# A change to a kernel

A Trainium2 kernel in Tile. Each change is traced through the code before it is run; then its result is given, and at the end why.

## The inputs

From the reference program:

~~~python
D_MODEL = 2048
BATCH = 1
SEQ = 1024
DEPTH = 1
D_MIX = D_MODEL
D_ATTN = D_MIX // 2
D_POOL = D_MIX - D_ATTN
HEAD_DIM = 128
N_HEADS = D_ATTN // HEAD_DIM
ROPE_DIM = HEAD_DIM // 4
ROPE_THETA = 500000.0
DILATED_PATTERNS = ((128, 1), (512, 4), (2048, 16))
POOL_WINDOWS = (2, 4, 8, 16)
N_POOL_GROUPS = len(POOL_WINDOWS)
POOL_GROUP_DIM = D_POOL // N_POOL_GROUPS
D_IN = 3 * D_ATTN + D_POOL + D_MIX
LN_EPS = 1e-5
DEEPNORM_ALPHA = (2.0 * DEPTH) ** 0.25
DEEPNORM_BETA = (8.0 * DEPTH) ** -0.25
kernel_name = "hybrid_dilated_attn_pool_deepnorm"
_drawn_inputs = setup_inputs
def setup_inputs(seed: int = 0) -> dict:
    key = jax.random.key(seed)
    ks = jax.random.split(key, 8)
    x = jax.random.normal(ks[0], (BATCH, SEQ, D_MODEL), jnp.float32)
    w_in = jax.random.normal(ks[1], (DEPTH, D_MODEL, D_IN), jnp.float32) * D_MODEL ** -0.5
    w_pool = jax.random.normal(ks[2], (DEPTH, N_POOL_GROUPS, POOL_GROUP_DIM, POOL_GROUP_DIM), jnp.float32) * POOL_GROUP_DIM ** -0.5
    pool_scale = 1.0 + 0.02 * jax.random.normal(ks[3], (DEPTH, D_POOL), jnp.float32)
    w_out = jax.random.normal(ks[4], (DEPTH, D_MIX, D_MODEL), jnp.float32) * (D_MIX ** -0.5) * DEEPNORM_BETA
    ln_gain = 1.0 + 0.02 * jax.random.normal(ks[5], (DEPTH, D_MODEL), jnp.float32)
    ln_bias = 0.02 * jax.random.normal(ks[6], (DEPTH, D_MODEL), jnp.float32)
    return {"x": x, "w_in": w_in, "w_pool": w_pool, "pool_scale": pool_scale,
            "w_out": w_out, "ln_gain": ln_gain, "ln_bias": ln_bias}
def setup_inputs(seed=0):
    import zlib
    import numpy as np
    out = dict(_drawn_inputs(seed))
    spreads = {}
    factors = {}
    for name, (base, spread) in spreads.items():
        noise = np.random.default_rng([zlib.crc32(name.encode()), seed]).standard_normal(out[name].shape)
        drawn = base * np.exp(spread * noise) if base else spread * noise
        out[name] = __import__('jax').numpy.asarray(drawn.astype(out[name].dtype))
    for name, factor in factors.items():
        out[name] = (out[name] * factor).astype(out[name].dtype)
    return out
~~~

## The kernel

This version passes the check below.

~~~python
import math
from collections import deque
from contextlib import ExitStack
import concourse.bass as bass
import concourse.tile as tile
from concourse import mybir
from concourse._compat import with_exitstack
F32 = mybir.dt.float32
F32R = mybir.dt.float32r
AF = mybir.ActivationFunctionType
ALU = mybir.AluOpType
PSUM = bass.MemoryType.PSUM
DRAM = bass.MemoryType.DRAM
P = 128
S = 1024
D = 2048
KC = D // P
NH = 8
NG = 4
WINDOWS = (2, 4, 8, 16)
PAD = 16
SCALE = 128.0 ** -0.5
ALPHA = 2.0 ** 0.25
EPS = 1e-5
Q0, K0, V0, U0, G0 = 0, 8, 16, 24, 32
class Background:
    def __init__(self, rate):
        self.steps = deque()
        self.rate = rate
        self.credit = 0.0
    def add(self, fn, tag=None):
        self.steps.append((fn, tag))
    def tick(self):
        if not self.steps:
            self.credit = 0.0
            return
        self.credit += self.rate
        while self.credit >= 1.0 and self.steps:
            self.credit -= 1.0
            self.steps.popleft()[0]()
    def drain(self, tag=None):
        if tag is not None and all(t != tag for _, t in self.steps):
            return
        while self.steps:
            fn, t = self.steps.popleft()
            fn()
            if tag is not None and t == tag:
                return
@with_exitstack
def kernel_body(
    ctx: ExitStack,
    tc: tile.TileContext,
    x_t: bass.AP,
    x_n: bass.AP,
    w_in: bass.AP,
    w_pool: bass.AP,
    pool_scale: bass.AP,
    w_out: bass.AP,
    ln_gain: bass.AP,
    ln_bias: bass.AP,
    ident_in: bass.AP,
    mask_in: bass.AP,
    rope_in: bass.AP,
    cor_in: bass.AP,
    out: bass.AP,
):
    nc = tc.nc
    PE, DVE, ACT, POOL, SP = nc.tensor, nc.vector, nc.scalar, nc.gpsimd, nc.sync
    big = ctx.enter_context(tc.tile_pool(name="big", bufs=1))
    wp = ctx.enter_context(tc.tile_pool(name="wp", bufs=3))
    dram = ctx.enter_context(tc.tile_pool(name="dram", bufs=1, space=DRAM))
    ctx.enter_context(tc.manual_schedule())
    y_d = [dram.tile([P, S], F32, name=f"y_d{c}") for c in range(KC)]
    gp_d = [dram.tile([P, S], F32, name=f"gp_d{c}") for c in range(4)]
    def split(hi, lo, src):
        ACT.activation(hi, src, AF.Copy)
        DVE.tensor_tensor(out=lo, in0=src, in1=hi, op=ALU.subtract)
    class Pieces:
        def __init__(self, sources, ahead):
            self.sources = sources
            self.ahead = ahead
            self.raw = deque()
            self.ready = deque()
            self.loaded = 0
            self.made = 0
        def load(self):
            if self.loaded < len(self.sources):
                t = wp.tile([P, 512], F32, name="w_raw")
                SP.dma_start(t, self.sources[self.loaded])
                self.raw.append(t)
                self.loaded += 1
        def split(self):
            if self.made < len(self.sources):
                t = self.raw.popleft()
                hi = wp.tile([P, 512], F32R, name="w_hi")
                lo = wp.tile([P, 512], F32R, name="w_lo")
                split(hi, lo, t)
                self.ready.append((hi, lo))
                self.made += 1
                self.load()
        def start(self):
            for _ in range(self.ahead + 1):
                self.load()
        def take(self):
            while self.made < len(self.sources) and len(self.ready) < self.ahead:
                self.split()
            return self.ready.popleft()
    front = ExitStack()
    at = front.enter_context(tc.tile_pool(name="at", bufs=1))
    ps = front.enter_context(tc.tile_pool(name="ps", bufs=1, space=PSUM))
    rounds = [[V0, Q0], [K0]]
    kinds = {}
    for h in range(NH):
        kinds[Q0 + h] = ("q", h)
        kinds[K0 + h] = ("k", h)
        kinds[V0 + h] = ("v", h)
        kinds[G0 + h] = ("g", h)
        kinds[U0 + h] = ("u", h)
        kinds[G0 + NH + h] = ("p", h)
    rounds = [[G0, Q0], [V0], [K0]]
    for h in range(1, NH):
        rounds += [[G0 + h], [Q0 + h], [V0 + h], [K0 + h]]
    rounds += [[G0 + NH + c] for c in range(4)]
    rounds += [[U0 + c] for c in range(4)]
    for g in (2, 3):
        rounds += [[U0 + 2 * g], [U0 + 2 * g + 1], [G0 + NH + 2 * g], [G0 + NH + 2 * g + 1]]
    order = []
    for r in rounds:
        for pc in range(4):
            for blk in r:
                order.append((blk, pc))
    pieces = Pieces([w_in[blk, pc] for blk, pc in order], 2)
    xh, xl = [None] * KC, [None] * KC
    x_raw = deque()
    def x_load(kc):
        t = at.tile([P, S], F32, name="p_t", bufs=3)
        SP.dma_start(t, x_t[kc])
        x_raw.append(t)
    def x_split(kc):
        t = x_raw.popleft()
        xh[kc] = big.tile([P, S], F32R, name=f"h{kc}")
        xl[kc] = big.tile([P, S], F32R, name=f"l{kc}")
        split(xh[kc], xl[kc], t)
    ident = at.tile([P, P], F32, name="ident")
    mask = at.tile([P, S], F32, name="mask")
    rope = at.tile([32, 2, S], F32, name="rope")
    cor = at.tile([P, NG, PAD], F32, name="cor")
    pscale = at.tile([P, 8], F32, name="pscale")
    def small(name):
        return at.tile([P, 1], F32, name=name, bufs=4)
    bg = Background(0.62)
    heads = {}
    gates = {}
    def qk_evac(ps_t, which, h):
        hi = at.tile([P, S], F32R, name=f"{which}_hi")
        lo = at.tile([P, S], F32R, name=f"{which}_lo")
        heads[which, h] = (hi, lo)
        swap = [(i + 16) % 32 for i in range(32)]
        for f in range(2):
            c = slice(f * 512, f * 512 + 512)
            r = at.tile([32, 512], F32, name="rot")
            DVE.stream_shuffle(r, ps_t[0:32, c], swap)
            DVE.tensor_tensor(out=ps_t[0:32, c], in0=ps_t[0:32, c], in1=rope[:, 0, c], op=ALU.mult)
            DVE.tensor_tensor(out=r, in0=r, in1=rope[:, 1, c], op=ALU.mult)
            DVE.tensor_tensor(out=ps_t[0:32, c], in0=ps_t[0:32, c], in1=r, op=ALU.add)
            split(hi[:, c], lo[:, c], ps_t[:, c])
    def v_evac(ps_t, h):
        vt = at.tile([P, S], F32, name="p_t", bufs=3)
        ACT.activation(vt, ps_t, AF.Copy)
        hi = at.tile([P, 8, P], F32R, name="v_hi")
        lo = at.tile([P, 8, P], F32R, name="v_lo")
        heads["v", h] = (hi, lo)
        def turn(f):
            t = ps.tile([P, 4, P], F32, name="t_ps")
            for j in range(4):
                PE.transpose(t[:, j, :], vt[:, (4 * f + j) * P:(4 * f + j + 1) * P], ident)
            split(hi[:, 4 * f:4 * f + 4, :], lo[:, 4 * f:4 * f + 4, :], t)
        bg.add(lambda: turn(0))
        bg.add(lambda: turn(1), ("v", h))
    def attention(h):
        st = {}
        def scores(b):
            qh, ql = heads["q", h]
            kh, kl = heads["k", h]
            n = (b + 1) * P
            off = S - n
            cuts = [(0, n)] if n <= 512 else [(0, 512), (512, n)] if n != 640 else [(0, 384), (384, 640)]
            pt = at.tile([P, S], F32, name="p_t", bufs=3)
            mx = []
            qs = slice(b * P, b * P + P)
            for i, (c0, c1) in enumerate(cuts):
                s = ps.tile([P, 512], F32, name="s_ps", bufs=2)
                w = c1 - c0
                for j, (a, k) in enumerate(((qh, kh), (qh, kl), (ql, kh))):
                    PE.matmul(s[:, :w], a[:, qs], k[:, c0:c1], start=j == 0, stop=j == 2)
                m = small(f"mx{i}")
                DVE.tensor_tensor_reduce(out=pt[:, c0:c1], in0=s[:, :w], in1=mask[:, off + c0:off + c1],
                                         op0=ALU.add, op1=ALU.max, scale=1.0, scalar=-3.0e38, accum_out=m)
                mx.append(m)
            nm = small("nm")
            if len(mx) == 2:
                DVE.tensor_scalar(nm, mx[0], mx[1], -SCALE, op0=ALU.max, op1=ALU.mult)
            else:
                DVE.tensor_scalar(nm, mx[0], -SCALE, None, op0=ALU.mult)
            den = small("den")
            ACT.activation(pt[:, :n], pt[:, :n], AF.Exp, scale=SCALE, bias=nm, accum_out=den)
            rd = small("rd")
            DVE.reciprocal(rd, den)
            DVE.tensor_scalar(pt[:, :n], pt[:, :n], rd, None, op0=ALU.mult)
            st["p", b] = pt
        def turn(m, j):
            t = ps.tile([P, 2, 2, P], F32, name="t_ps")
            last = j == m
            for i in range(2):
                kc = 2 * j + i
                for e in range(2):
                    b = 2 * m + e
                    if kc > b:
                        continue
                    PE.transpose(t[:, i, e, :], st["p", b][:, kc * P:kc * P + P], ident)
            hi = at.tile([P, 2, 2, P], F32R, name="pt_hi", bufs=2)
            lo = at.tile([P, 2, 2, P], F32R, name="pt_lo", bufs=2)
            st["t", m, j] = (hi, lo)
            if last:
                split(hi[:, 0], lo[:, 0], t[:, 0])
                split(hi[:, 1, 1], lo[:, 1, 1], t[:, 1, 1])
            else:
                split(hi, lo, t)
        def values(m, j):
            vh, vl = heads["v", h]
            hi, lo = st.pop(("t", m, j))
            if j == 0:
                st["o", m] = ps.tile([P, 2, P], F32, name="o_ps")
            o = st["o", m]
            for i in range(2):
                kc = 2 * j + i
                e0 = 1 if j == m and i == 1 else 0
                for n, (a, b) in enumerate(((vh, hi), (vl, hi), (vh, lo))):
                    PE.matmul(o[:, e0:2], a[:, kc, :], b[:, i, e0:2, :],
                              start=kc == 0 and n == 0, stop=kc == 2 * m + 1 and n == 2)
            if j == m:
                y = at.tile([P, 256], F32, name="y_st", bufs=2)
                c = slice(m * 256, m * 256 + 256)
                DVE.tensor_tensor(out=y, in0=st.pop(("o", m)).rearrange("p a b -> p (a b)"),
                                  in1=gates[h][:, c], op=ALU.mult)
                SP.dma_start(y_d[h][:, c], y)
        bg.add(lambda: scores(0))
        bg.add(lambda: scores(1))
        for m in range(4):
            if m < 3:
                bg.add(lambda m=m: scores(2 * m + 2))
            else:
                bg.add(lambda: None)
            for j in range(m + 1):
                def step(m=m, j=j):
                    turn(m, j)
                    if j > 0:
                        values(m, j - 1)
                bg.add(step)
            if m < 3:
                bg.add(lambda m=m: scores(2 * m + 3), ("s", h) if m == 2 else None)
            bg.add(lambda m=m: values(m, m), ("a", h) if m == 3 else None)
    pool_st = {}
    def u_evac(ps_t, c):
        g = c // 2
        w = WINDOWS[g]
        u = at.tile([P, PAD + S], F32, name="p_t", bufs=3)
        POOL.memset(u[:, :PAD], 0.0)
        ACT.activation(u[:, PAD:], ps_t, AF.Copy)
        a = [at.tile([P, PAD + S], F32, name="p_t", bufs=3) for _ in range(2 if w > 2 else 1)]
        hi = at.tile([P, S], F32R, name="q_hi" if c % 2 == 0 else "k_hi")
        lo = at.tile([P, S], F32R, name="q_lo" if c % 2 == 0 else "k_lo")
        pool_st["c", c] = (hi, lo)
        src, k, sh = u, 0, 1
        end = PAD + S
        while sh < w:
            def shift(src=src, dst=a[k % 2], sh=sh):
                lo_c = 2 * sh - 1
                DVE.tensor_tensor(out=dst[:, lo_c:end], in0=src[:, lo_c:end],
                                  in1=src[:, lo_c - sh:end - sh], op=ALU.add)
            bg.add(shift)
            src = a[k % 2]
            k += 1
            sh *= 2
        def mean(tw=src):
            DVE.tensor_tensor(out=tw[:, PAD:2 * PAD], in0=tw[:, PAD:2 * PAD], in1=cor[:, g, :], op=ALU.mult)
            DVE.scalar_tensor_tensor(out=tw[:, PAD:], in0=tw[:, PAD:], scalar=1.0 / w, in1=u[:, PAD:],
                                     op0=ALU.mult, op1=ALU.subtract)
        def parts(tw=src):
            split(hi, lo, tw[:, PAD:])
        bg.add(mean)
        bg.add(parts, ("u", c))
        if c % 2 == 1:
            pool_project(g)
    def pool_project(g):
        def weights():
            t = wp.tile([P, 512], F32, name="y_raw")
            SP.dma_start(t, w_pool[g])
            hi = at.tile([P, 512], F32R, name="pt_hi", bufs=2)
            lo = at.tile([P, 512], F32R, name="pt_lo", bufs=2)
            split(hi, lo, t)
            pool_st["w", g] = (hi, lo)
        bg.steps.appendleft((weights, None))
        for d in range(2):
            if g < 2:
                def fetch(c=2 * g + d):
                    pool_st["g", c] = at.tile([P, S], F32, name="p_t", bufs=3)
                    SP.dma_start(pool_st["g", c], gp_d[c])
                bg.add(fetch)
            for f in range(2):
                def proj(d=d, f=f):
                    if f == 0:
                        pool_st["o", 2 * g + d] = at.tile([P, S], F32, name="gate", bufs=2)
                    po = pool_st["o", 2 * g + d]
                    wh, wl = pool_st["w", g]
                    t = ps.tile([P, 512], F32, name="s_ps", bufs=2)
                    cs = slice(f * 512, f * 512 + 512)
                    for c in range(2):
                        uh, ul = pool_st["c", 2 * g + c]
                        ws = slice(c * 256 + d * P, c * 256 + d * P + P)
                        for n, (a, b) in enumerate(((wh, uh), (wh, ul), (wl, uh))):
                            PE.matmul(t, a[:, ws], b[:, cs], start=c == 0 and n == 0, stop=c == 1 and n == 2)
                    DVE.tensor_scalar(po[:, cs], t, pscale[:, 2 * g + d:2 * g + d + 1], None, op0=ALU.mult)
                bg.add(proj, ("po", 2 * g + d) if f == 1 else None)
            if g < 2:
                bg.add(lambda d=d: pool_gate(2 * g + d, None))
    def pool_gate(c, ps_t):
        if ps_t is None:
            t = pool_st.pop(("g", c))
        else:
            t = at.tile([P, S], F32, name="p_t", bufs=3)
            ACT.activation(t, ps_t, AF.Silu)
        DVE.tensor_tensor(out=t, in0=t, in1=pool_st.pop(("o", c)), op=ALU.mult)
        SP.dma_start(y_d[NH + c], t)
    def evac(blk, ps_t):
        kind, i = kinds[blk]
        if kind in "qk":
            if i > 0:
                bg.drain(("s", i - 1))
            qk_evac(ps_t, kind, i)
            if kind == "k":
                attention(i)
        elif kind == "v":
            if i > 0:
                bg.drain(("a", i - 1))
            v_evac(ps_t, i)
        elif kind == "g":
            gates[i] = at.tile([P, S], F32, name="gate", bufs=2)
            ACT.activation(gates[i], ps_t, AF.Silu)
        elif kind == "p":
            if i < 4:
                t = at.tile([P, S], F32, name="gate", bufs=2)
                ACT.activation(t, ps_t, AF.Silu)
                SP.dma_start(gp_d[i], t)
            else:
                bg.drain(("po", i))
                pool_gate(i, ps_t)
        else:
            bg.drain()
            u_evac(ps_t, i)
    for kc in range(3):
        x_load(kc)
        if kc == 0:
            pieces.start()
    SP.dma_start(ident, ident_in)
    SP.dma_start(rope, rope_in)
    SP.dma_start(mask, mask_in)
    SP.dma_start(cor, cor_in)
    SP.dma_start(pscale, pool_scale)
    for r, blocks in enumerate(rounds):
        tiles = [ps.tile([P, S], F32, name="mm_ps", bufs=2) for _ in blocks]
        for kc in range(KC):
            if r == 0:
                x_split(kc)
                if kc + 3 < KC:
                    x_load(kc + 3)
            if kc % 4 == 0:
                w = [pieces.take() for _ in blocks]
            for t, (wh, wl) in zip(tiles, w):
                es = slice((kc % 4) * P, (kc % 4) * P + P)
                for n, (a, b) in enumerate(((wh, xh), (wh, xl), (wl, xh))):
                    for f in range(2):
                        c = slice(f * 512, f * 512 + 512)
                        PE.matmul(t[:, c], a[:, es], b[kc][:, c], start=kc == 0 and n == 0,
                                  stop=kc == KC - 1 and n == 2)
                bg.tick()
        for blk, t in zip(blocks, tiles):
            evac(blk, t)
    bg.drain()
    front.close()
    zp = ctx.enter_context(tc.tile_pool(name="zp", bufs=1))
    ps2 = ctx.enter_context(tc.tile_pool(name="ps2", bufs=8, space=PSUM))
    gain = zp.tile([P, D], F32, name="gain")
    bias = zp.tile([P, D], F32, name="bias")
    half = zp.tile([P, 1], F32, name="half")
    POOL.memset(half, -0.5)
    pieces = Pieces([w_out[d, k] for sg in range(2) for d in range(4 - sg) for k in range(KC)], 2)
    yt, last = {}, {}
    y_raw = deque()
    def slot(k, sg, shape):
        i = k // 2 + 8 * sg
        return (big.tile(shape, F32R, name=f"h{i}"), big.tile(shape, F32R, name=f"l{i}"))
    def side_load(src):
        t = wp.tile([P, 512], F32, name="y_raw")
        SP.dma_start(t, src)
        y_raw.append(t)
    def y_load(k, sg):
        side_load(y_d[k][:, sg * 512:sg * 512 + 512])
    def side_split(tiles, k, sg):
        if k % 2 == 0:
            tiles[k // 2, sg] = slot(k, sg, [P, 2, 512])
        hi, lo = tiles[k // 2, sg]
        split(hi[:, k % 2], lo[:, k % 2], y_raw.popleft())
    zs = {}
    def z_load(st):
        z = zp.tile([P, D], F32, name="z", bufs=4)
        SP.dma_start(z, x_n[st])
        stats = zp.tile([P, 4, 6], F32, name="stats", bufs=4)
        zs[st] = (z, stats)
    def residual(st, d, t):
        z, stats = zs[st]
        c = slice(d * 512, d * 512 + 512)
        DVE.scalar_tensor_tensor(out=z[:, c], in0=z[:, c], scalar=ALPHA, in1=t, op0=ALU.mult, op1=ALU.add)
        DVE.bn_stats(out=stats[:, d, :], in_=z[:, c])
    def norm(st):
        z, stats = zs[st]
        mv = zp.tile([P, 2], F32, name="mv", bufs=2)
        DVE.bn_aggr(out=mv, in_=stats)
        rs = zp.tile([P, 1], F32, name="rs", bufs=2)
        DVE.tensor_scalar(rs, mv[:, 1:2], EPS, None, op0=ALU.add)
        POOL.tensor_tensor(out=rs, in0=rs, in1=half, op=ALU.pow)
        for f in range(4):
            c = slice(f * 512, f * 512 + 512)
            DVE.scalar_tensor_tensor(out=z[:, c], in0=z[:, c], scalar=mv[:, 0:1], in1=gain[:, c],
                                     op0=ALU.subtract, op1=ALU.mult)
            DVE.scalar_tensor_tensor(out=z[:, c], in0=z[:, c], scalar=rs, in1=bias[:, c],
                                     op0=ALU.mult, op1=ALU.add)
            if f % 2 == 1:
                c = slice(f * 512 - 512, f * 512 + 512)
                SP.dma_start(out[st * P:st * P + P, c], z[:, c])
    def mm3(o, k, st, wh, wl):
        hi, lo = yt[k // 2, st // 4]
        ss = slice((st % 4) * P, (st % 4) * P + P)
        for n, (a, b) in enumerate(((hi, wh), (hi, wl), (lo, wh))):
            PE.matmul(o, a[:, k % 2, ss], b, start=k == 0 and n == 0, stop=k == KC - 1 and n == 2)
    pieces.start()
    for k in range(3):
        y_load(k, 0)
    for sg in range(2):
        for d in range(4 - sg):
            tiles = [ps2.tile([P, 512], F32, name="o2") for _ in range(4)]
            for k in range(KC):
                if sg == 0 and d == 0:
                    side_split(yt, k, 0)
                    if k + 3 < KC:
                        y_load(k + 3, 0)
                    if k == 3:
                        SP.dma_start(gain, bass.AP(tensor=ln_gain.tensor, offset=ln_gain.offset, ap=[[0, P], [1, D]]))
                        SP.dma_start(bias, bass.AP(tensor=ln_bias.tensor, offset=ln_bias.offset, ap=[[0, P], [1, D]]))
                    if k >= 4 and k % 2 == 0 and k < 12:
                        z_load(k // 2 - 2)
                if sg == 0 and d == 2:
                    y_load(k, 1)
                    if k >= 2:
                        side_split(yt, k - 2, 1)
                if sg == 0 and d == 3 and k < 2:
                    side_split(yt, KC - 2 + k, 1)
                if sg == 1 and d >= 1 and k % 2 == 0:
                    n = k // 2 + 8 * (d - 1)
                    side_load(w_out[3, n])
                    if n >= 1:
                        side_split(last, n - 1, 0)
                wh, wl = pieces.take()
                for i in range(4):
                    mm3(tiles[i], k, 4 * sg + i, wh, wl)
            for i in range(4):
                residual(4 * sg + i, d, tiles[i])
        if sg == 0:
            for i in range(4):
                norm(i)
                z_load(4 + i)
    side_split(last, KC - 1, 0)
    for st in range(4, 8):
        t = ps2.tile([P, 512], F32, name="o2")
        for k in range(KC):
            wh, wl = last[k // 2, 0]
            mm3(t, k, st, wh[:, k % 2], wl[:, k % 2])
        residual(st, 3, t)
        norm(st)
def _constants(np):
    half = 16
    inv = (np.float32(500000.0) ** (-(np.float32(2.0) * np.arange(half, dtype=np.float32)) / np.float32(32))).astype(np.float32)
    ang = (np.arange(S, dtype=np.float32)[:, None] * inv[None, :]).astype(np.float32).astype(np.float64)
    cos = np.cos(ang).T.astype(np.float32)
    sin = np.sin(ang).T.astype(np.float32)
    rope = np.stack([np.concatenate([cos, cos]), np.concatenate([-sin, sin])], axis=1)
    dist = np.arange(P)[:, None] - np.arange(S)[None, :] + (S - P)
    count = (((dist >= 0) & (dist <= 128)).astype(np.int64) + ((dist >= 0) & (dist <= 512) & (dist % 4 == 0))
             + ((dist >= 0) & (dist % 16 == 0)))
    mask = np.where(count > 0, np.log(np.maximum(count, 1)) / SCALE, -1e30).astype(np.float32)
    cor = np.ones((P, NG, PAD), np.float32)
    for g, w in enumerate(WINDOWS):
        cor[:, g, :w] = (w / (np.arange(w) + 1.0)).astype(np.float32)
    return np.eye(P, dtype=np.float32), mask, np.ascontiguousarray(rope), cor
def kernel(**inputs):
    import numpy as np
    import concourse.bacc as _bacc
    from concourse.bass_utils import run_bass_kernel_spmd as _run
    x = np.asarray(inputs["x"])[0]
    w_in = np.asarray(inputs["w_in"])[0]
    w_pool = np.asarray(inputs["w_pool"])[0]
    w_out = np.asarray(inputs["w_out"])[0]
    ident, mask, rope, cor = _constants(np)
    host = {
        "x_t": x.T.reshape(KC, P, S),
        "x_n": x.reshape(S // P, P, D),
        "w_in": w_in.reshape(4, 4, P, 48, P).transpose(3, 0, 2, 1, 4).reshape(48, 4, P, 512),
        "w_pool": w_pool.reshape(NG, 2, P, 256).transpose(0, 2, 1, 3).reshape(NG, P, 512),
        "pool_scale": np.asarray(inputs["pool_scale"])[0].reshape(8, P).T,
        "w_out": w_out.reshape(KC, P, 4, 512).transpose(2, 0, 1, 3),
        "ln_gain": np.asarray(inputs["ln_gain"]),
        "ln_bias": np.asarray(inputs["ln_bias"]),
        "ident": ident, "mask": mask, "rope": rope, "cor": cor,
    }
    nc = _bacc.Bacc("TRN2", target_bir_lowering=False, num_devices=1, dynamic_dma_scratch_size=1024)
    arrays, args = {}, []
    for name, a in host.items():
        a = np.ascontiguousarray(a)
        arrays[f"in_{name}_dram"] = a
        args.append(nc.dram_tensor(f"in_{name}_dram", a.shape, mybir.dt.from_np(a.dtype), kind="ExternalInput").ap())
    args.append(nc.dram_tensor("out_0_dram", (S, D), F32, kind="ExternalOutput").ap())
    with tile.TileContext(nc) as tc:
        kernel_body(tc, *args)
    r = _run(nc, [arrays], core_ids=[0])
    return r.results[0]["out_0_dram"].reshape(1, S, D)
~~~

## The check

Each version is built for the chip and then run in the instruction-level simulator with its race detector on. The run must end, and the outputs must be finite and agree with the reference within bounds. A version can fail by a data race, a semaphore race, a deadlock, NaN or inf, wrong values, a read of memory that it has not written, or a refusal by the build. The simulator fills memory that was never written with NaN and refuses most reads of bytes that still belong to an earlier tile. Tile gives a tile its slot at its first write; tiles of one tag take their slots in the order in which the code first writes them, while other ready work may be reordered; a deadlock over slots is found when the kernel is built.

## Change 1, to the kernel above

~~~diff
--- before.py
+++ after.py
@@ -28,9 +28,20 @@
         self.steps = deque()
         self.rate = rate
         self.credit = 0.0
+        self.held = []
+    def later(self, fn, ticks):
+        self.held.append([ticks, fn])
+    def flush(self):
+        for _, fn in self.held:
+            fn()
+        self.held = []
     def add(self, fn, tag=None):
         self.steps.append((fn, tag))
     def tick(self):
+        for h in self.held:
+            h[0] -= 1
+        while self.held and self.held[0][0] <= 0:
+            self.held.pop(0)[1]()
         if not self.steps:
             self.credit = 0.0
             return
@@ -67,7 +78,7 @@
     nc = tc.nc
     PE, DVE, ACT, POOL, SP = nc.tensor, nc.vector, nc.scalar, nc.gpsimd, nc.sync
     big = ctx.enter_context(tc.tile_pool(name="big", bufs=1))
-    wp = ctx.enter_context(tc.tile_pool(name="wp", bufs=3))
+    wp = ctx.enter_context(tc.tile_pool(name="wp", bufs=1))
     dram = ctx.enter_context(tc.tile_pool(name="dram", bufs=1, space=DRAM))
     ctx.enter_context(tc.manual_schedule())
     y_d = [dram.tile([P, S], F32, name=f"y_d{c}") for c in range(KC)]
@@ -76,39 +87,44 @@
         ACT.activation(hi, src, AF.Copy)
         DVE.tensor_tensor(out=lo, in0=src, in1=hi, op=ALU.subtract)
     class Pieces:
-        def __init__(self, sources, ahead):
+        def __init__(self, sources, n_raw, n_split):
             self.sources = sources
-            self.ahead = ahead
+            self.n_raw = n_raw
+            self.n_split = n_split
             self.raw = deque()
             self.ready = deque()
             self.loaded = 0
             self.made = 0
+            self.done = 0
         def load(self):
             if self.loaded < len(self.sources):
-                t = wp.tile([P, 512], F32, name="w_raw")
+                t = wp.tile([P, 512], F32, name="w_raw", bufs=self.n_raw)
                 SP.dma_start(t, self.sources[self.loaded])
                 self.raw.append(t)
                 self.loaded += 1
         def split(self):
             if self.made < len(self.sources):
                 t = self.raw.popleft()
-                hi = wp.tile([P, 512], F32R, name="w_hi")
-                lo = wp.tile([P, 512], F32R, name="w_lo")
+                hi = wp.tile([P, 512], F32R, name="w_hi", bufs=self.n_split)
+                lo = wp.tile([P, 512], F32R, name="w_lo", bufs=self.n_split)
                 split(hi, lo, t)
                 self.ready.append((hi, lo))
                 self.made += 1
                 self.load()
         def start(self):
-            for _ in range(self.ahead + 1):
+            for _ in range(self.n_raw):
                 self.load()
+        def fill(self):
+            while self.made < len(self.sources) and self.made - self.done < self.n_split:
+                self.split()
         def take(self):
-            while self.made < len(self.sources) and len(self.ready) < self.ahead:
-                self.split()
+            self.fill()
             return self.ready.popleft()
-    front = ExitStack()
-    at = front.enter_context(tc.tile_pool(name="at", bufs=1))
-    ps = front.enter_context(tc.tile_pool(name="ps", bufs=1, space=PSUM))
-    rounds = [[V0, Q0], [K0]]
+        def retire(self):
+            self.done += 1
+    ps = ctx.enter_context(tc.tile_pool(name="ps", bufs=1, space=PSUM))
+    at_stack = ExitStack()
+    at = at_stack.enter_context(tc.tile_pool(name="at", bufs=1))
     kinds = {}
     for h in range(NH):
         kinds[Q0 + h] = ("q", h)
@@ -117,7 +133,7 @@
         kinds[G0 + h] = ("g", h)
         kinds[U0 + h] = ("u", h)
         kinds[G0 + NH + h] = ("p", h)
-    rounds = [[G0, Q0], [V0], [K0]]
+    rounds = [[V0, G0, Q0], [K0]]
     for h in range(1, NH):
         rounds += [[G0 + h], [Q0 + h], [V0 + h], [K0 + h]]
     rounds += [[G0 + NH + c] for c in range(4)]
@@ -129,18 +145,22 @@
         for pc in range(4):
             for blk in r:
                 order.append((blk, pc))
-    pieces = Pieces([w_in[blk, pc] for blk, pc in order], 2)
+    sources = [w_in[blk, pc] for blk, pc in order]
+    sources += [w_out[d, k] for sg in range(2) for d in range(4 - sg) for k in range(KC)]
+    pieces = Pieces(sources, 3, 4)
     xh, xl = [None] * KC, [None] * KC
     x_raw = deque()
     def x_load(kc):
         t = at.tile([P, S], F32, name="p_t", bufs=3)
-        SP.dma_start(t, x_t[kc])
+        for c in ((slice(0, 512), slice(512, 1024)) if kc == 0 else (slice(0, S),)):
+            SP.dma_start(t[:, c], x_t[kc][:, c])
         x_raw.append(t)
     def x_split(kc):
         t = x_raw.popleft()
         xh[kc] = big.tile([P, S], F32R, name=f"h{kc}")
         xl[kc] = big.tile([P, S], F32R, name=f"l{kc}")
-        split(xh[kc], xl[kc], t)
+        for c in ((slice(0, 512), slice(512, 1024)) if kc == 0 else (slice(0, S),)):
+            split(xh[kc][:, c], xl[kc][:, c], t[:, c])
     ident = at.tile([P, P], F32, name="ident")
     mask = at.tile([P, S], F32, name="mask")
     rope = at.tile([32, 2, S], F32, name="rope")
@@ -151,22 +171,31 @@
     bg = Background(0.62)
     heads = {}
     gates = {}
-    def qk_evac(ps_t, which, h):
+    def qk_evac(halves, which, h):
         hi = at.tile([P, S], F32R, name=f"{which}_hi")
         lo = at.tile([P, S], F32R, name=f"{which}_lo")
         heads[which, h] = (hi, lo)
         swap = [(i + 16) % 32 for i in range(32)]
+        cols = [slice(0, 512), slice(512, 1024)]
+        rot = at.tile([32, S], F32, name="rot")
+        def swapped():
+            for t, c in zip(halves, cols):
+                DVE.stream_shuffle(rot[:, c], t[0:32], swap)
+        def cosine():
+            for t, c in zip(halves, cols):
+                DVE.tensor_tensor(out=t[0:32], in0=t[0:32], in1=rope[:, 0, c], op=ALU.mult)
+                POOL.tensor_tensor(out=rot[:, c], in0=rot[:, c], in1=rope[:, 1, c], op=ALU.mult)
+        def total(f):
+            t = halves[f][0:32]
+            DVE.tensor_tensor(out=t, in0=t, in1=rot[:, cols[f]], op=ALU.add)
+            ACT.activation(hi[:, cols[f]], halves[f], AF.Copy)
+        def rest(f):
+            DVE.tensor_tensor(out=lo[:, cols[f]], in0=halves[f], in1=hi[:, cols[f]], op=ALU.subtract)
+        return [swapped, cosine, lambda: total(0), lambda: (total(1), rest(0)), lambda: rest(1)]
+    def v_evac(halves, h):
+        vt = at.tile([P, S], F32, name="p_t", bufs=3)
         for f in range(2):
-            c = slice(f * 512, f * 512 + 512)
-            r = at.tile([32, 512], F32, name="rot")
-            DVE.stream_shuffle(r, ps_t[0:32, c], swap)
-            DVE.tensor_tensor(out=ps_t[0:32, c], in0=ps_t[0:32, c], in1=rope[:, 0, c], op=ALU.mult)
-            DVE.tensor_tensor(out=r, in0=r, in1=rope[:, 1, c], op=ALU.mult)
-            DVE.tensor_tensor(out=ps_t[0:32, c], in0=ps_t[0:32, c], in1=r, op=ALU.add)
-            split(hi[:, c], lo[:, c], ps_t[:, c])
-    def v_evac(ps_t, h):
-        vt = at.tile([P, S], F32, name="p_t", bufs=3)
-        ACT.activation(vt, ps_t, AF.Copy)
+            ACT.activation(vt[:, f * 512:f * 512 + 512], halves[f], AF.Copy)
         hi = at.tile([P, 8, P], F32R, name="v_hi")
         lo = at.tile([P, 8, P], F32R, name="v_lo")
         heads["v", h] = (hi, lo)
@@ -239,11 +268,13 @@
                     PE.matmul(o[:, e0:2], a[:, kc, :], b[:, i, e0:2, :],
                               start=kc == 0 and n == 0, stop=kc == 2 * m + 1 and n == 2)
             if j == m:
-                y = at.tile([P, 256], F32, name="y_st", bufs=2)
+                if m % 2 == 0:
+                    st["y"] = at.tile([P, 512], F32, name="y_st")
+                y = st["y"][:, (m % 2) * 256:(m % 2) * 256 + 256]
                 c = slice(m * 256, m * 256 + 256)
                 DVE.tensor_tensor(out=y, in0=st.pop(("o", m)).rearrange("p a b -> p (a b)"),
                                   in1=gates[h][:, c], op=ALU.mult)
-                SP.dma_start(y_d[h][:, c], y)
+                bg.later(lambda y=y, c=c: SP.dma_start(y_d[h][:, c], y), 2)
         bg.add(lambda: scores(0))
         bg.add(lambda: scores(1))
         for m in range(4):
@@ -261,16 +292,31 @@
                 bg.add(lambda m=m: scores(2 * m + 3), ("s", h) if m == 2 else None)
             bg.add(lambda m=m: values(m, m), ("a", h) if m == 3 else None)
     pool_st = {}
-    def u_evac(ps_t, c):
+    def u_evac(halves, c):
         g = c // 2
         w = WINDOWS[g]
         u = at.tile([P, PAD + S], F32, name="p_t", bufs=3)
         POOL.memset(u[:, :PAD], 0.0)
-        ACT.activation(u[:, PAD:], ps_t, AF.Copy)
+        for f in range(2):
+            ACT.activation(u[:, PAD + f * 512:PAD + f * 512 + 512], halves[f], AF.Copy)
         a = [at.tile([P, PAD + S], F32, name="p_t", bufs=3) for _ in range(2 if w > 2 else 1)]
-        hi = at.tile([P, S], F32R, name="q_hi" if c % 2 == 0 else "k_hi")
-        lo = at.tile([P, S], F32R, name="q_lo" if c % 2 == 0 else "k_lo")
-        pool_st["c", c] = (hi, lo)
+        if g < 2:
+            def fetch():
+                pool_st["g", c] = at.tile([P, S], F32, name="gate", bufs=2)
+                SP.dma_start(pool_st["g", c], gp_d[c])
+            bg.add(fetch)
+        if c % 2 == 0:
+            def load_weights():
+                pool_st["wr", g] = at.tile([P, 512], F32, name="y_st")
+                SP.dma_start(pool_st["wr", g], w_pool[g])
+            bg.add(load_weights)
+        else:
+            def weights():
+                hi = at.tile([P, 512], F32R, name="pt_hi", bufs=2)
+                lo = at.tile([P, 512], F32R, name="pt_lo", bufs=2)
+                split(hi, lo, pool_st.pop(("wr", g)))
+                pool_st["w", g] = (hi, lo)
+            bg.add(weights)
         src, k, sh = u, 0, 1
         end = PAD + S
         while sh < w:
@@ -287,30 +333,20 @@
             DVE.scalar_tensor_tensor(out=tw[:, PAD:], in0=tw[:, PAD:], scalar=1.0 / w, in1=u[:, PAD:],
                                      op0=ALU.mult, op1=ALU.subtract)
         def parts(tw=src):
+            hi = at.tile([P, S], F32R, name="q_hi" if c % 2 == 0 else "k_hi")
+            lo = at.tile([P, S], F32R, name="q_lo" if c % 2 == 0 else "k_lo")
+            pool_st["c", c] = (hi, lo)
             split(hi, lo, tw[:, PAD:])
         bg.add(mean)
         bg.add(parts, ("u", c))
         if c % 2 == 1:
             pool_project(g)
     def pool_project(g):
-        def weights():
-            t = wp.tile([P, 512], F32, name="y_raw")
-            SP.dma_start(t, w_pool[g])
-            hi = at.tile([P, 512], F32R, name="pt_hi", bufs=2)
-            lo = at.tile([P, 512], F32R, name="pt_lo", bufs=2)
-            split(hi, lo, t)
-            pool_st["w", g] = (hi, lo)
-        bg.steps.appendleft((weights, None))
         for d in range(2):
-            if g < 2:
-                def fetch(c=2 * g + d):
-                    pool_st["g", c] = at.tile([P, S], F32, name="p_t", bufs=3)
-                    SP.dma_start(pool_st["g", c], gp_d[c])
-                bg.add(fetch)
             for f in range(2):
                 def proj(d=d, f=f):
                     if f == 0:
-                        pool_st["o", 2 * g + d] = at.tile([P, S], F32, name="gate", bufs=2)
+                        pool_st["o", 2 * g + d] = at.tile([P, S], F32, name=("v_hi", "v_lo")[d])
                     po = pool_st["o", 2 * g + d]
                     wh, wl = pool_st["w", g]
                     t = ps.tile([P, 512], F32, name="s_ps", bufs=2)
@@ -324,20 +360,24 @@
                 bg.add(proj, ("po", 2 * g + d) if f == 1 else None)
             if g < 2:
                 bg.add(lambda d=d: pool_gate(2 * g + d, None))
+    def silu(t, halves):
+        for f in range(2):
+            ACT.activation(t[:, f * 512:f * 512 + 512], halves[f], AF.Silu)
     def pool_gate(c, ps_t):
         if ps_t is None:
             t = pool_st.pop(("g", c))
         else:
-            t = at.tile([P, S], F32, name="p_t", bufs=3)
-            ACT.activation(t, ps_t, AF.Silu)
+            t = at.tile([P, S], F32, name="gate", bufs=2)
+            silu(t, ps_t)
         DVE.tensor_tensor(out=t, in0=t, in1=pool_st.pop(("o", c)), op=ALU.mult)
-        SP.dma_start(y_d[NH + c], t)
+        bg.later(lambda: SP.dma_start(y_d[NH + c], t), 2)
     def evac(blk, ps_t):
         kind, i = kinds[blk]
         if kind in "qk":
             if i > 0:
                 bg.drain(("s", i - 1))
-            qk_evac(ps_t, kind, i)
+            for fn in reversed(qk_evac(ps_t, kind, i)):
+                bg.steps.appendleft((fn, None))
             if kind == "k":
                 attention(i)
         elif kind == "v":
@@ -346,76 +386,104 @@
             v_evac(ps_t, i)
         elif kind == "g":
             gates[i] = at.tile([P, S], F32, name="gate", bufs=2)
-            ACT.activation(gates[i], ps_t, AF.Silu)
+            silu(gates[i], ps_t)
         elif kind == "p":
             if i < 4:
                 t = at.tile([P, S], F32, name="gate", bufs=2)
-                ACT.activation(t, ps_t, AF.Silu)
-                SP.dma_start(gp_d[i], t)
+                silu(t, ps_t)
+                bg.later(lambda: SP.dma_start(gp_d[i], t), 3)
             else:
                 bg.drain(("po", i))
                 pool_gate(i, ps_t)
         else:
-            bg.drain()
+            if i == 0:
+                bg.drain()
+            else:
+                bg.drain(("u", i - 1))
             u_evac(ps_t, i)
-    for kc in range(3):
+    pieces.load()
+    x_load(0)
+    pieces.load()
+    pieces.load()
+    for kc in range(1, 3):
         x_load(kc)
-        if kc == 0:
-            pieces.start()
-    SP.dma_start(ident, ident_in)
-    SP.dma_start(rope, rope_in)
-    SP.dma_start(mask, mask_in)
-    SP.dma_start(cor, cor_in)
-    SP.dma_start(pscale, pool_scale)
+    def constants():
+        SP.dma_start(ident, ident_in)
+        SP.dma_start(rope, rope_in)
+        SP.dma_start(mask, mask_in)
+        SP.dma_start(cor, cor_in)
+        SP.dma_start(pscale, pool_scale)
+    yt, last = {}, {}
+    y_raw = deque()
+    def slot(k, sg):
+        i = k // 2 + 8 * sg
+        return (big.tile([P, 2, 512], F32R, name=f"h{i}"), big.tile([P, 2, 512], F32R, name=f"l{i}"))
+    def side_load(src, tag):
+        pool = at if tag == "p_t" else zp
+        t = pool.tile([P, 512], F32, name=tag, bufs=3)
+        SP.dma_start(t, src)
+        y_raw.append(t)
+    def y_load(k, sg, tag):
+        side_load(y_d[k][:, sg * 512:sg * 512 + 512], tag)
+    def side_split(tiles, k, sg):
+        if k % 2 == 0:
+            tiles[k // 2, sg] = slot(k, sg)
+        hi, lo = tiles[k // 2, sg]
+        split(hi[:, k % 2], lo[:, k % 2], y_raw.popleft())
+    def halves_of(t):
+        return [t[:, 0:512], t[:, 512:1024]]
+    pieces.split()
+    x_split(0)
     for r, blocks in enumerate(rounds):
-        tiles = [ps.tile([P, S], F32, name="mm_ps", bufs=2) for _ in blocks]
+        tiles = []
+        if r >= len(rounds) - 12:
+            bg.rate = 1.0
+        for i in range(len(blocks)):
+            if r == 0 and i == 0:
+                tiles.append([ps.tile([P, 512], F32, name="t_ps"), ps.tile([P, 512], F32, name="o_ps")])
+            elif i < 2:
+                tiles.append(halves_of(ps.tile([P, S], F32, name="mm_ps", bufs=2)))
+            else:
+                tiles.append([ps.tile([P, 512], F32, name="s_ps", bufs=2) for _ in range(2)])
         for kc in range(KC):
-            if r == 0:
-                x_split(kc)
-                if kc + 3 < KC:
-                    x_load(kc + 3)
             if kc % 4 == 0:
                 w = [pieces.take() for _ in blocks]
+            if r == 0:
+                for n in ((1, 2) if kc == 0 else (kc + 2,)):
+                    if n < KC:
+                        x_split(n)
+                    if n + 2 < KC:
+                        x_load(n + 2)
+                if kc == 8:
+                    constants()
+            if r == len(rounds) - 1 and kc in (6, 9, 12):
+                y_load((kc - 6) // 3, 0, "p_t")
+            if r == len(rounds) - 1 and kc in (12, 15):
+                side_split(yt, (kc - 12) // 3, 0)
             for t, (wh, wl) in zip(tiles, w):
                 es = slice((kc % 4) * P, (kc % 4) * P + P)
                 for n, (a, b) in enumerate(((wh, xh), (wh, xl), (wl, xh))):
                     for f in range(2):
                         c = slice(f * 512, f * 512 + 512)
-                        PE.matmul(t[:, c], a[:, es], b[kc][:, c], start=kc == 0 and n == 0,
+                        PE.matmul(t[f], a[:, es], b[kc][:, c], start=kc == 0 and n == 0,
                                   stop=kc == KC - 1 and n == 2)
+                if kc % 4 == 3:
+                    pieces.retire()
+                    pieces.fill()
                 bg.tick()
         for blk, t in zip(blocks, tiles):
             evac(blk, t)
-    bg.drain()
-    front.close()
-    zp = ctx.enter_context(tc.tile_pool(name="zp", bufs=1))
-    ps2 = ctx.enter_context(tc.tile_pool(name="ps2", bufs=8, space=PSUM))
-    gain = zp.tile([P, D], F32, name="gain")
-    bias = zp.tile([P, D], F32, name="bias")
-    half = zp.tile([P, 1], F32, name="half")
-    POOL.memset(half, -0.5)
-    pieces = Pieces([w_out[d, k] for sg in range(2) for d in range(4 - sg) for k in range(KC)], 2)
-    yt, last = {}, {}
-    y_raw = deque()
-    def slot(k, sg, shape):
-        i = k // 2 + 8 * sg
-        return (big.tile(shape, F32R, name=f"h{i}"), big.tile(shape, F32R, name=f"l{i}"))
-    def side_load(src):
-        t = wp.tile([P, 512], F32, name="y_raw")
-        SP.dma_start(t, src)
-        y_raw.append(t)
-    def y_load(k, sg):
-        side_load(y_d[k][:, sg * 512:sg * 512 + 512])
-    def side_split(tiles, k, sg):
-        if k % 2 == 0:
-            tiles[k // 2, sg] = slot(k, sg, [P, 2, 512])
-        hi, lo = tiles[k // 2, sg]
-        split(hi[:, k % 2], lo[:, k % 2], y_raw.popleft())
+    def banks(n):
+        if n % 2:
+            a, b = [halves_of(ps.tile([P, S], F32, name="mm_ps", bufs=2)) for _ in range(2)]
+            return [a[0], b[0], a[1], b[1]]
+        return ([ps.tile([P, 512], F32, name="s_ps", bufs=2) for _ in range(2)]
+                + [ps.tile([P, 512], F32, name="t_ps"), ps.tile([P, 512], F32, name="o_ps")])
     zs = {}
     def z_load(st):
-        z = zp.tile([P, D], F32, name="z", bufs=4)
+        z = zp.tile([P, D], F32, name="z", bufs=6)
         SP.dma_start(z, x_n[st])
-        stats = zp.tile([P, 4, 6], F32, name="stats", bufs=4)
+        stats = zp.tile([P, 4, 6], F32, name="stats", bufs=6)
         zs[st] = (z, stats)
     def residual(st, d, t):
         z, stats = zs[st]
@@ -425,11 +493,12 @@
     def norm(st):
         z, stats = zs[st]
         mv = zp.tile([P, 2], F32, name="mv", bufs=2)
-        DVE.bn_aggr(out=mv, in_=stats)
         rs = zp.tile([P, 1], F32, name="rs", bufs=2)
-        DVE.tensor_scalar(rs, mv[:, 1:2], EPS, None, op0=ALU.add)
-        POOL.tensor_tensor(out=rs, in0=rs, in1=half, op=ALU.pow)
-        for f in range(4):
+        def moments():
+            DVE.bn_aggr(out=mv, in_=stats)
+            DVE.tensor_scalar(rs, mv[:, 1:2], EPS, None, op0=ALU.add)
+            POOL.tensor_tensor(out=rs, in0=rs, in1=half, op=ALU.pow)
+        def scaled(f):
             c = slice(f * 512, f * 512 + 512)
             DVE.scalar_tensor_tensor(out=z[:, c], in0=z[:, c], scalar=mv[:, 0:1], in1=gain[:, c],
                                      op0=ALU.subtract, op1=ALU.mult)
@@ -437,56 +506,78 @@
                                      op0=ALU.mult, op1=ALU.add)
             if f % 2 == 1:
                 c = slice(f * 512 - 512, f * 512 + 512)
-                SP.dma_start(out[st * P:st * P + P, c], z[:, c])
+                bg.later(lambda: SP.dma_start(out[st * P:st * P + P, c], z[:, c]), 3)
+        return [moments] + [lambda f=f: scaled(f) for f in range(4)]
     def mm3(o, k, st, wh, wl):
         hi, lo = yt[k // 2, st // 4]
         ss = slice((st % 4) * P, (st % 4) * P + P)
         for n, (a, b) in enumerate(((hi, wh), (hi, wl), (lo, wh))):
             PE.matmul(o, a[:, k % 2, ss], b, start=k == 0 and n == 0, stop=k == KC - 1 and n == 2)
-    pieces.start()
-    for k in range(3):
-        y_load(k, 0)
+        bg.tick()
+    bg.rate = 0.5
     for sg in range(2):
         for d in range(4 - sg):
-            tiles = [ps2.tile([P, 512], F32, name="o2") for _ in range(4)]
+            tiles = banks(4 * sg + d)
             for k in range(KC):
                 if sg == 0 and d == 0:
-                    side_split(yt, k, 0)
                     if k + 3 < KC:
-                        y_load(k + 3, 0)
-                    if k == 3:
-                        SP.dma_start(gain, bass.AP(tensor=ln_gain.tensor, offset=ln_gain.offset, ap=[[0, P], [1, D]]))
-                        SP.dma_start(bias, bass.AP(tensor=ln_bias.tensor, offset=ln_bias.offset, ap=[[0, P], [1, D]]))
-                    if k >= 4 and k % 2 == 0 and k < 12:
-                        z_load(k // 2 - 2)
+                        y_load(k + 3, 0, "p_t")
+                    if k >= 2:
+                        side_split(yt, k, 0)
                 if sg == 0 and d == 2:
-                    y_load(k, 1)
+                    y_load(k, 1, "y_raw")
                     if k >= 2:
                         side_split(yt, k - 2, 1)
                 if sg == 0 and d == 3 and k < 2:
                     side_split(yt, KC - 2 + k, 1)
                 if sg == 1 and d >= 1 and k % 2 == 0:
                     n = k // 2 + 8 * (d - 1)
-                    side_load(w_out[3, n])
+                    side_load(w_out[3, n], "y_raw")
                     if n >= 1:
                         side_split(last, n - 1, 0)
                 wh, wl = pieces.take()
                 for i in range(4):
                     mm3(tiles[i], k, 4 * sg + i, wh, wl)
+                pieces.retire()
+            if sg == 0 and d == 0:
+                bg.drain()
+                bg.flush()
+                at_stack.close()
+                zp = ctx.enter_context(tc.tile_pool(name="zp", bufs=1))
+                gain = zp.tile([P, D], F32, name="gain")
+                bias = zp.tile([P, D], F32, name="bias")
+                half = zp.tile([P, 1], F32, name="half")
+                POOL.memset(half, -0.5)
+                for i in range(4):
+                    bg.add(lambda i=i: z_load(i))
+                    for _ in range(3):
+                        bg.add(lambda: None)
+                for t, src in ((gain, ln_gain), (bias, ln_bias)):
+                    bg.later(lambda t=t, src=src: SP.dma_start(
+                        t, bass.AP(tensor=src.tensor, offset=src.offset, ap=[[0, P], [1, D]])), 70)
             for i in range(4):
-                residual(4 * sg + i, d, tiles[i])
+                bg.add(lambda i=i, d=d, sg=sg, t=tiles[i]: residual(4 * sg + i, d, t))
         if sg == 0:
+            z_load(4)
+            z_load(5)
             for i in range(4):
-                norm(i)
-                z_load(4 + i)
+                for fn in norm(i):
+                    bg.add(fn)
+                if i in (1, 2):
+                    bg.add(lambda i=i: z_load(5 + i))
     side_split(last, KC - 1, 0)
+    pool4 = banks(7) + banks(6)
     for st in range(4, 8):
-        t = ps2.tile([P, 512], F32, name="o2")
+        t = pool4[st - 4]
         for k in range(KC):
             wh, wl = last[k // 2, 0]
             mm3(t, k, st, wh[:, k % 2], wl[:, k % 2])
+        bg.drain()
         residual(st, 3, t)
-        norm(st)
+        for fn in norm(st):
+            bg.add(fn)
+    bg.drain()
+    bg.flush()
 def _constants(np):
     half = 16
     inv = (np.float32(500000.0) ** (-(np.float32(2.0) * np.arange(half, dtype=np.float32)) / np.float32(32))).astype(np.float32)
~~~

### Trace

1. Diff in order.
- `Background`: `held`, `later`, `flush`; `tick` first ages held entries and pops from the front.
- `wp`: bufs 1 with per-tag counts: `w_raw` 3, `w_hi`/`w_lo` 4. `Pieces` gains `done`, `fill`, `retire`.
- `ps` lives to the end; `at` has its own stack. Round 0 is `[V0, G0, Q0]`; `w_out` pieces join the one source list.
- `x_load`/`x_split` are halved at kc 0. `qk_evac` becomes five queued steps; `rot` is [32,1024], and its product with sine is on POOL.
- `y_st` is one [P,512] tile with delayed DMAs. Pool gates move to tag `gate`, pool weights to `y_st`, outputs to `v_hi`/`v_lo`.
- The last round starts y loads (`p_t`) and splits into `h0`/`l0`.
- The output phase uses `banks(n)`, queued residuals and norms, and `z` bufs 6.

2. Space. Before, per partition: big 32*4096 = 131072, wp 12*2048 = 24576.
`at`: p_t 3*4160 = 12480, mask 4096, rope 8192, ident 512, cor 256, pscale 32, smalls 640, rot 2048, q/k 16384, v 8192, pt_hi/lo 8192, y_st 2048, gate 8192, which is 71264. The total is 226912.
After: wp 11*2048 = 22528, and `at` 73312 because rot doubles. The total is again 226912, under 229376 less 1024.
`zp`: gain and bias 16384, z 49152, stats 576, y_raw 6144, smalls 160, giving 72416, below the 73312 that `at` returns. PSUM: mm_ps 2*2, s_ps 2, t_ps 1, o_ps 1, eight banks.

3. Round 0. V0 sits in t_ps/o_ps, G0 in mm_ps, Q0 in two s_ps. `take` fills four pieces and pops three; each block's `retire` at kc 3 follows its last matmul, then `fill` makes one. x: 0, 1, 2 are loaded; each split(n) precedes load(n+2), so three p_t suffice, and x15 is split at kc 13. Constants are loaded at kc 8, before any rope or turn. `order` is built from the new rounds, so pieces match blocks.

4. Rope steps. `swapped` reads PSUM before `cosine` overwrites it; POOL touches only `rot` and `rope`, both SBUF, which respects its lack of PSUM access. `total` has one PSUM input. Could the mm_ps tile be reused first? Q's five steps go to the queue front and finish about 7 ticks into the V round, which uses the other mm_ps; the K round takes Q's after that. K's case is the same two rounds later.

5. Does a drain let a new `y_st` be written before the old DMA is emitted? `drain` does not tick. After K evac the queue holds 5 rope + 23 attention steps. At 0.62, step 16 (`values(1,1)`) runs at tick 26, its DMA at 28. The drain to tag s after tick 32 ends at step 21. Then 5 Q rope steps and `values(2,2)` run at about tick 9 of the V round, the first write of the second tile, well after. `values(3,3)` may run inside the drain to tag a, in the same tile; its DMA comes two ticks into the K round, before the next head's `values(0,0)`. Head 7 has no drain, steps 22 and 28 at ticks 36 and 46. Closed.

6. Does `gate` block? At P1 evac head 7 still needs `gates[7]`, but P0's tile was sent at tick 3 of P1's round, so a free slot exists. U phase, rate 1.0: U1 to P7 rounds have 16 ticks for at most 12 steps. `fetch(0)`, `fetch(1)` hold two gate tiles; `pool_gate(0)`, `(1)` send them before `fetch(2)` in the U3 round. `gp_d[3]` is stored at tick 3 of U0's round, before its fetch in U4's.
`v_hi` for output 2g is read by `pool_gate` before the next group writes it. `y_st` weights are split before the next load.

7. Last round. At kc 12 `side_split(yt, 0, 0)` takes `h0`; x piece 0 was last read at kc 0 of that round. y loads 0, 1, 2 hold three p_t; u7 and its scratch died in P6's round. Splits 0 and 1 fall at kc 12 and 15.

8. Output d 0: `y_load(k + 3)` now precedes `side_split(yt, k, 0)`. Entering, y2 is outstanding; k 0 adds y3, k 1 adds y4, k 2 asks for y5 with three p_t slots full, and y2's split is next in the code. Is that a cycle? The SP DMA of y5 waits for ACT and DVE to read y2. Those reads need y2's load, already earlier on SP, and `h1`/`l1`, whose last readers are front-phase matmuls on PE. Those matmuls need w pieces whose raw loads also precede y5 on SP. ACT and DVE work ahead of the split needs nothing SP issues after y5. So the engine queues form no cycle. It does ask that the builder place the split while y5 waits for a slot. This repeats every k to 12.

9. `y_d[15]` is stored two ticks into k 0 and loaded at k 12. After d 0, `drain` and `flush` precede `at_stack.close()`, and all p_t y tiles have been split. `side_load` resolves `zp` only for tag `y_raw`, first at d 2.

10. Queue after d 0: 16 z-load/filler steps and 4 residuals, 40 ticks at rate 0.5 against 64. Banks alternate between two groups of four, so a group is read before its reuse. Gain and bias are held for 70 ticks; can they block later entries in front order? They go out in d 2, and the first norm queues only after d 3. Closed.

11. Group change: 4 residuals, 20 norm steps and 2 z loads make 26 steps, 52 ticks of 64. z6 takes z0's slot after z0's outputs have been emitted (3 ticks against 10), and z7 takes z1's likewise. z6 and z7 arrive before their residuals. `mv`/`rs` with two slots are first written norm by norm. y_raw at d 2 holds k-2, k-1, k, exactly three. `last` overwrites h0 to h7 after sg 0 ended.

12. Tail: `pool4[0..3]` are the mm_ps halves, four distinct banks; the s/t/o tiles of `banks(6)` are never written or read. Each `drain` before `residual(st, 3, t)` completes the d 2 residuals; the final drain and flush emit the last stores.

13. No read precedes its writer, and the byte total equals the old one. The riskiest access is y5's load into a full p_t tag at k 2; it closes on `split(hi[:, k % 2], lo[:, k % 2], y_raw.popleft())`, whose inputs all precede y5 on SP. If the builder could not place that split first, a slot deadlock would be met. The forecast is a pass, with that as the residual doubt.

Verdict before the run: it passes the check (chance of passing: 70 in 100).

### Result

The version passed the check.

## Why change 1 passed

A near version deadlocked:

~~~text
DeadlockException: Deadlock detected!
Tile w_hi_147 (needed by I-149, InstActivation from kernel.py::76) is waiting for a slot of tag 'w_hi' (without tag= or offset=, a tile's tag is its name) of pool 'wp' (bufs=4); all of that tag's slots are held by w_hi_123, w_hi_129, w_hi_135, w_hi_141.
Tile w_raw_151 (needed by I-152, InstDMACopy from kernel.py::90) is waiting for a slot of tag 'w_raw' (without tag= or offset=, a tile's tag is its name) of pool 'wp' (bufs=3); all of that tag's slots are held by w_raw_133, w_raw_139, w_raw_145.
If the tiles on a line above must be live at the same time, raise bufs= for their tag or give some of them another tag.
[cut]
~~~

From that version to this one (the hunks that bear on the fault; 14 others are left out):

~~~diff
--- before.py
+++ after.py
@@ -85,4 +96,5 @@
             self.loaded = 0
             self.made = 0
+            self.done = 0
         def load(self):
             if self.loaded < len(self.sources):
@@ -103,8 +115,12 @@
             for _ in range(self.n_raw):
                 self.load()
+        def fill(self):
+            while self.made < len(self.sources) and self.made - self.done < self.n_split:
+                self.split()
         def take(self):
-            while self.made < len(self.sources) and len(self.ready) < self.n_split - 1:
-                self.split()
+            self.fill()
             return self.ready.popleft()
+        def retire(self):
+            self.done += 1
     ps = ctx.enter_context(tc.tile_pool(name="ps", bufs=1, space=PSUM))
     at_stack = ExitStack()
@@ -405,22 +433,32 @@
     def halves_of(t):
         return [t[:, 0:512], t[:, 512:1024]]
+    pieces.split()
+    x_split(0)
     for r, blocks in enumerate(rounds):
         tiles = []
+        if r >= len(rounds) - 12:
+            bg.rate = 1.0
         for i in range(len(blocks)):
-            if i < 2:
+            if r == 0 and i == 0:
+                tiles.append([ps.tile([P, 512], F32, name="t_ps"), ps.tile([P, 512], F32, name="o_ps")])
+            elif i < 2:
                 tiles.append(halves_of(ps.tile([P, S], F32, name="mm_ps", bufs=2)))
             else:
                 tiles.append([ps.tile([P, 512], F32, name="s_ps", bufs=2) for _ in range(2)])
         for kc in range(KC):
+            if kc % 4 == 0:
+                w = [pieces.take() for _ in blocks]
             if r == 0:
-                x_split(kc)
-                if kc + 3 < KC:
-                    x_load(kc + 3)
-            if r == len(rounds) - 1 and kc in (9, 12):
-                y_load((kc - 9) // 3, 0, "p_t")
+                for n in ((1, 2) if kc == 0 else (kc + 2,)):
+                    if n < KC:
+                        x_split(n)
+                    if n + 2 < KC:
+                        x_load(n + 2)
+                if kc == 8:
+                    constants()
+            if r == len(rounds) - 1 and kc in (6, 9, 12):
+                y_load((kc - 6) // 3, 0, "p_t")
             if r == len(rounds) - 1 and kc in (12, 15):
                 side_split(yt, (kc - 12) // 3, 0)
-            if kc % 4 == 0:
-                w = [pieces.take() for _ in blocks]
             for t, (wh, wl) in zip(tiles, w):
                 es = slice((kc % 4) * P, (kc % 4) * P + P)
@@ -430,11 +468,14 @@
                         PE.matmul(t[f], a[:, es], b[kc][:, c], start=kc == 0 and n == 0,
                                   stop=kc == KC - 1 and n == 2)
+                if kc % 4 == 3:
+                    pieces.retire()
+                    pieces.fill()
                 bg.tick()
         for blk, t in zip(blocks, tiles):
             evac(blk, t)
-    bg.drain()
     def banks(n):
         if n % 2:
-            return [h for _ in range(2) for h in halves_of(ps.tile([P, S], F32, name="mm_ps", bufs=2))]
+            a, b = [halves_of(ps.tile([P, S], F32, name="mm_ps", bufs=2)) for _ in range(2)]
+            return [a[0], b[0], a[1], b[1]]
         return ([ps.tile([P, 512], F32, name="s_ps", bufs=2) for _ in range(2)]
                 + [ps.tile([P, 512], F32, name="t_ps"), ps.tile([P, 512], F32, name="o_ps")])
@@ -499,17 +539,21 @@
                 for i in range(4):
                     mm3(tiles[i], k, 4 * sg + i, wh, wl)
+                pieces.retire()
             if sg == 0 and d == 0:
+                bg.drain()
+                bg.flush()
                 at_stack.close()
                 zp = ctx.enter_context(tc.tile_pool(name="zp", bufs=1))
-                for i in range(4):
-                    z_load(i)
                 gain = zp.tile([P, D], F32, name="gain")
                 bias = zp.tile([P, D], F32, name="bias")
                 half = zp.tile([P, 1], F32, name="half")
                 POOL.memset(half, -0.5)
-                SP.dma_start(gain, bass.AP(tensor=ln_gain.tensor, offset=ln_gain.offset, ap=[[0, P], [1, D]]))
-                SP.dma_start(bias, bass.AP(tensor=ln_bias.tensor, offset=ln_bias.offset, ap=[[0, P], [1, D]]))
-                for i in range(16):
-                    bg.add(lambda: None)
+                for i in range(4):
+                    bg.add(lambda i=i: z_load(i))
+                    for _ in range(3):
+                        bg.add(lambda: None)
+                for t, src in ((gain, ln_gain), (bias, ln_bias)):
+                    bg.later(lambda t=t, src=src: SP.dma_start(
+                        t, bass.AP(tensor=src.tensor, offset=src.offset, ap=[[0, P], [1, D]])), 70)
             for i in range(4):
                 bg.add(lambda i=i, d=d, sg=sg, t=tiles[i]: residual(4 * sg + i, d, t))
~~~

The weak point is round 0, where three blocks take pieces before any matmul. The near version's `take` ran `while self.made < len(self.sources) and len(self.ready) < self.n_split - 1`, which counts only unpopped pieces. With the message's bufs=4, the first take makes three, the second a fourth and the third a fifth, with two popped and two ready. That fifth split is the named `w_hi_147`, with four older tiles holding the tag.

The first piece is freed only by its kc 3 matmuls. They need `x_split(1)` to `x_split(3)`, which the near version wrote after the takes, so likely behind the blocked activation on ACT. Its DVE and DMA followers are stuck too: `w_raw_151` waits on three held raw tiles.

The new bound is `self.made - self.done < self.n_split`. It stops at four, because popped pieces count until `retire`. `pieces.retire()` and `pieces.fill()` stand after the block's kc 3 matmuls, when x up to piece 5 has been split in code order. The output phase retires after its four `mm3` calls. The rule is from the message and code: under `tc.manual_schedule()`, which keeps each engine's written order, a tile beyond bufs needs a release that nothing queued behind its own first write on the same engine may supply.

On a chip. No chip run of this version is shown, and a pass in the simulator leaves that open.

The trace in hindsight. Step 3 decided it by counting four made, three popped and the later retire, though it never asked what a fifth split would block. Step 13 instead called y5's load riskiest.

Step 11 is false: "3 ticks against 10". z0's last norm step is the ninth queued and z6's load the fifteenth: six steps, 12 ticks at 0.5.

Step 12 is false: "Each `drain` before `residual(st, 3, t)` completes the d 2 residuals". Those four steps need 8 ticks and st 4's matmuls give 16, so they are already done.

Steps 8 and 13 left placement of y2's split to a guess about the builder; the pass settles that for this build. The byte counts, including 226912 bytes, recount correctly.

To carry over. When a change takes several prefetched tiles before their first consumer, count popped tiles still in use as well as ready ones against bufs. Then check that the consumers freeing a slot need nothing queued behind the next tile's write.
